# A change to a kernel

A Trainium2 kernel in raw Bass. Each change is traced through the code before it is run; then its result is given, and at the end why.

## The inputs

From the reference program:

~~~python
D_MODEL = 2048
BATCH = 1
SEQ = 256
DEPTH = 1
CHUNK = 64
Q_BLOCK = 128
D_PLE = 256
EPS = 1e-6
POOL_WIDTH = D_MODEL // 2
POOL_WINDOWS = (2, 4, 8, 16)
POOL_GROUPS = len(POOL_WINDOWS)
POOL_GROUP_WIDTH = POOL_WIDTH // POOL_GROUPS
V_HEAD = 128
MLA_HEADS = (D_MODEL // 2) // V_HEAD
MLA_WIDTH = MLA_HEADS * V_HEAD
QK_NOPE = 128
QK_ROPE = 64
QK_HEAD = QK_NOPE + QK_ROPE
Q_LORA = 512
KV_LORA = 512
ROPE_THETA = 10000.0
MIX_WIDTH = POOL_WIDTH + MLA_WIDTH
IN_COLS = POOL_WIDTH + Q_LORA + KV_LORA + QK_ROPE
PEER_HEADS = 8
PEER_NKEYS = 128
PEER_EXPERTS = PEER_NKEYS * PEER_NKEYS
PEER_DKEY = 256
PEER_HALF = PEER_DKEY // 2
PEER_TOPK = 16
PEER_TOK_BLOCK = 128
N_ATT_HEADS = 8
HEAD_DIM = 128
ATT_WIDTH = N_ATT_HEADS * HEAD_DIM
MOBA_BLOCK = 256
MOBA_TOPK = 3
Q_CHUNK = 128
N_SGU_GROUPS = 8
SGU_GROUP_DIM = 128
SGU_WIDTH = N_SGU_GROUPS * SGU_GROUP_DIM
SGU_CHUNK = 128
IN_WIDTH = 4 * ATT_WIDTH + 3 * SGU_WIDTH + 2 * D_MODEL
NEG_INF = -1e30
def setup_inputs(seed=0):
    out = dict(first_inputs(seed))
    for name, value in second_inputs(seed + 1).items():
        if name != "x":
            out[name + "_2"] = value
    return out
def setup_inputs(seed=0):
    import zlib
    import numpy as np
    out = dict(_drawn_inputs(seed))
    spreads = {}
    factors = {'mix_norm_gain': 3.028,
     'q_lat_gain': 8.0,
     'kv_lat_gain': 6.671,
     'q_norm_gain': 8.0,
     'k_norm_gain': 7.377,
     'ple_norm_gain': 193.078,
     'norm_g_2': 8.0,
     'q_norm_g_2': 34.932,
     'k_norm_g_2': 90.876,
     'sgu_norm_g_2': 24.292,
     'b_spatial_2': 9.861,
     'ffn_norm_gain': 4.114}
    for name, (base, spread) in spreads.items():
        noise = np.random.default_rng([zlib.crc32(name.encode()), seed]).standard_normal(out[name].shape)
        drawn = base * np.exp(spread * noise) if base else spread * noise
        out[name] = __import__('jax').numpy.asarray(drawn.astype(out[name].dtype))
    for name, factor in factors.items():
        out[name] = (out[name] * factor).astype(out[name].dtype)
    return out
~~~

## The kernel

This version passes the check below. Parts that the changes do not touch are left out, as marked.

~~~python
from contextlib import ExitStack
import numpy as np
import concourse.bass as bass
from concourse import mybir
F32, F32R = mybir.dt.float32, mybir.dt.float32r
I32, U32 = mybir.dt.int32, mybir.dt.uint32
ALU, ACT = mybir.AluOpType, mybir.ActivationFunctionType
AX = mybir.AxisListType.X
S = 256
NT = 2
D = 2048
DK = 16
EPS = 1e-6
POOL_W, POOL_WINDOWS = 1024, (2, 4, 8, 16)
NH, QN, QR, LORA = 8, 128, 64, 512
QH = QN + QR
CHUNK = 64
NKEYS = 128
AW = 1024
CW = 2048
NC = 512
RAW = 4
SPL = 2
GR = 8
UNITS = 16
LAG = 2
DIAGS = 8
TAIL = UNITS - LAG
ROW_ORDER = [(kind, unit, j) for p in range(UNITS) for j in range(16) for kind, unit in (("u", p + LAG), ("v", p)) if unit < UNITS]
ROW_AT = {what: n for n, what in enumerate(ROW_ORDER)}
EARLY = 2
SCHEDULE = (["d", "", "", "d", "", "", "", "d", "", "d", "", "s", "s"],
            ["dr", "r", "dr", "r", "r", "dr", "r", "dr", "r", "r", "sr", "r", "s"],
            ["dr", "r", "dr", "r", "r", "dr", "r", "dr", "r", "r", "sr", "r", "s"],
            ["p"] + ["r"] * 12)
NEG = -1e30
Z_W = D + QR
RSTD = 0
KEYS = 41
C_IN, C_ROPE, C_POOL, C_UQ, C_UKV, C_OUT, C_KEYS, C_PQ, C_PROJ, C_GATE, C_IN2, C_MERGE, C_OUT2, CHUNKS = (
    0, 16, 17, 18, 21, 25, 41, 42, 58, 60, 76, 132, 180, 196)
B_IN, B_ROPE, B_UQ, B_UKV, B_POOL, B_OUT, B_PQ, B_PROJ, B_GATE, B_IN2, B_MERGE, B_OUT2 = (
    0, 4, 5, 8, 12, 16, 20, 24, 28, 32, 46, 62)
E_MIX, E_FFN, E_PLE, E_NORM2, E_MERGED = range(5)
COLS, _at = {}, 0
for _n, _w in (("mix", 16), ("ffn", 16), ("ple", 16), ("norm2", 16), ("pool_scale", 8), ("q_lat", 4), ("kv_lat", 4),
               ("b_spatial", 8), ("q_nope", 1), ("k_nope", 1)):
    COLS[_n] = _at
    _at += _w
N_COLS = _at
ROWS, _at = {}, 0
for _n, _w in (("q_norm", QH), ("k_norm", QH), ("q_norm2", 128), ("k_norm2", 128), ("sgu", 128), ("inv_freq", 32),
               ("iota", 16)):
    ROWS[_n] = _at
    _at += _w
N_ROWS = _at
GAINS = {E_MIX: COLS["mix"], E_FFN: COLS["ffn"], E_PLE: COLS["ple"], E_NORM2: COLS["norm2"], E_MERGED: None}
SIGNALS = (
    "hi_done", "lo_done", "used", "evac0", "evac1", "consts",
    "turned", "turned_hi", "turned_lo", "squared", "mean_ok", "root_ok", "rstd_ok", "angle_ok", "sin_ok",
    "lat_T", "lat_hi", "lat_lo", "lat_sq", "lat_mean", "lat_root",
    "pool_mm", "pool_hi", "pool_lo", "ypool_mm", "ypool_hi", "ypool_lo",
    "head_sq", "head_mean", "head_root", "heads_ok", "head_T", "head_put_v", "head_put_a",
    "score_mm", "score_masked", "score_max", "score_exp", "prob_ok", "prob_T", "prob_put_v", "prob_put_a",
    "pv_mm", "pv_hi", "pv_lo",
    "proj_mm", "query_T", "query_hi", "query_lo", "query_mm", "query_out", "pT_hi", "pT_lo", "chosen", "early_used",
    "idx1_ok", "u_used", "v_used", "tail_used", "gate_in", "gate_exp", "act_ok", "w_ok", "diag_ok", "peer_in", "emb_ok",
    "grp_sq", "grp_mean", "grp_root", "grp_ok", "silu_a", "head2_T", "head2_put_v", "head2_put_a",
    "score2_mm", "score2_masked", "score2_max", "score2_exp", "prob2_ok", "prob2_T", "prob2_put_v", "prob2_put_a",
    "pv2_mm", "pv2_out", "att_T", "att_hi", "att_lo", "ws_ok",
    "gelu_ok", "sgu_sq", "sgu_ok", "silu_b", "sgu_mm", "sgu_out", "sgu_gated", "sgu_T", "sgu_hi", "sgu_lo",
    "merged_ok", "v_step",
    "load_x", "load_cols", "load_rows", "load_pos", "load_pool_op", "load_p", "load_ffn", "load_ws", "load_out",
)
def build(nc, x, cols, rows, positions, ffn_gain, pool_op, p_t, w_spatial_t, weights, expert_u, expert_v, out):
    with ExitStack() as ctx:
        def sb(name, shape, dt=F32):
            return ctx.enter_context(nc.sbuf_tensor(name, shape, dt))
        def placed():
            return -(-nc.sbuf_base // 32) * 32
        def over(name, base, at, shape, dt=F32R):
            return nc.alloc_sbuf_tensor_at(name, [128] + shape, dt, offset=base + 4 * at)
        sem = {n: ctx.enter_context(nc.semaphore(n)) for n in SIGNALS}
        landed = [ctx.enter_context(nc.semaphore(f"landed{r}")) for r in range(RAW)]
        row_in = [ctx.enter_context(nc.semaphore(f"row_in{r}")) for r in range(GR)]
        early_in = [ctx.enter_context(nc.semaphore(f"early_in{r}")) for r in range(2)]
        raw = sb("raw", [128, RAW, CW])
        whi = sb("whi", [128, SPL, CW], F32R)
        wlo = sb("wlo", [128, SPL, CW], F32R)
        xT_at = placed()
        xT = sb("xT", [128, 2, DK * S], F32R)
        h = sb("h", [128, NT, D])
        W_at = placed()
        W = sb("W", [128, 20736])
        colv = sb("colv", [128, N_COLS])
        rowv = sb("rowv", [128, N_ROWS])
        ident = sb("ident", [128, 128])
        mask = sb("mask", [128, 2, 256])
        tmp = sb("tmp", [128, 1024])
        pos = sb("pos", [128, NT], I32)
        trig = sb("trig", [128, 2, NT, 32])
# ... lines 102 to 105 left out
        ps = ctx.enter_context(nc.psum_tensor("ps", [128, 8, 512], F32))
        def w(at, *shape):
            n = int(np.prod(shape))
            v = W[:, at:at + n]
            if len(shape) == 2:
                v = v.rearrange("p (a b) -> p a b", a=shape[0])
            elif len(shape) == 3:
                v = v.rearrange("p (a b c) -> p a b c", a=shape[0], b=shape[1])
            return v
        def row(name, n):
            return rowv[:, ROWS[name]:ROWS[name] + n]
        def heads(ap, n):
            return ap.rearrange("p (h d) -> p h d", h=n)
        def per_head(ap, n, d):
            return ap.unsqueeze(2).broadcast_to([128, n, d])
        def per_dim(ap, n, d):
            return ap.unsqueeze(1).broadcast_to([128, n, d])
        def two(ap, g):
            return ap[:, 2 * g:2 * g + 2, :].rearrange("p k s -> p (k s)")
        xh = xT[:, 0, :].rearrange("p (k s) -> p k s", k=DK)
        xl = xT[:, 1, :].rearrange("p (k s) -> p k s", k=DK)
        POOL_OP = w(15488, 2, 4, 256)
# ... lines 128 to 137 left out
        KH, KL = over("KH", W_at, 16384, [CW]), over("KL", W_at, 18432, [CW])
# ... lines 139 to 154 left out
        B = w(0, NT, 7 * AW)
# ... lines 156 to 162 left out
        def part2(t, s, n=1):
            return B[:, t, s * AW:(s + n) * AW]
        o2 = [part2(0, 0), part2(1, 0)]
        def split_into(c):
            return (KH[:, :], KL[:, :]) if c == C_KEYS else (whi[:, c % SPL, :], wlo[:, c % SPL, :])
        def banks_of(b):
            return 2 * (b % 2)
        def evac_of(b):
            return sem[f"evac{b % 2}"], b // 2 + 1
        class Topk:
            def __init__(self, nh, at):
                self.nh = nh
                def piece(size, *shape):
                    nonlocal at
                    at += nh * size
                    v = tmp[:, at - nh * size:at]
                    if len(shape) == 2:
                        return v.rearrange("p (h a b) -> p h a b", a=shape[0], b=shape[1])
                    return v.rearrange("p (h a) -> p h a", h=nh)
                self.cand = piece(256, 16, 16)
                self.best, best_u, self.best_f = (piece(32, 2, 16) for _ in range(3))
# ... lines 184 to 191 left out
        def sync_program(sp):
            for t in range(NT):
                sp.dma_start(h[:, t, :], x[t * 128:(t + 1) * 128, :]).then_inc(sem["load_x"], 16)
            for c in range(CHUNKS):
                if c >= RAW:
                    sp.wait_ge(sem["used"], c - RAW + 1)
                sp.dma_start(raw[:, c % RAW, :], weights[c]).then_inc(landed[c % RAW], 16)
        def gpsimd_program(g):
            g.memset(tmp[:, 0:128], 1.0).then_inc(sem["consts"], 1)
            g.wait_ge(sem["consts"], 1)
            g.affine_select(out=ident[:, :], in_=tmp[:, 0:128], compare_op=ALU.is_equal, fill=0.0, base=0,
                            pattern=[[-1, 128]], channel_multiplier=1).then_inc(sem["consts"], 1)
            g.memset(mask[:, :, :], 0.0).then_inc(sem["consts"], 1)
            g.wait_ge(sem["consts"], 3)
            g.memset(mask[0:CHUNK, 0, 128 + CHUNK:256], NEG).then_inc(sem["consts"], 1)
            g.affine_select(out=mask[:, 1, 128:256], in_=mask[:, 1, 128:256], compare_op=ALU.is_ge, fill=NEG, base=0,
                            pattern=[[-1, 128]], channel_multiplier=1).then_inc(sem["consts"], 1)
            def gather(dst, table, t, c, signal):
                g.indirect_dma_start(dst, None, table[:, :],
                                     bass.IndirectOffsetOnAxis(idx[:, t, c:c + 1], 0)).then_inc(signal, 16)
            for r in range(EARLY * 16):
                g.wait_ge(sem["chosen"], 1)
                if r >= 2:
                    g.wait_ge(sem["early_used"], r - 1)
                gather(early[r % 2], expert_u, 0, r, early_in[r % 2])
            g.wait_ge(sem["early_used"], EARLY * 16)
            g.wait_ge(sem["pT_lo"], 1)
            g.wait_ge(sem["query_out"], 8)
            g.wait_ge(evac_of(B_PROJ + 3)[0], evac_of(B_PROJ + 3)[1])
            g.wait_ge(evac_of(B_PROJ + 2)[0], evac_of(B_PROJ + 2)[1])
            g.wait_ge(sem["chosen"], 4)
            for n, (kind, unit, j) in enumerate(ROW_ORDER):
                if n >= GR:
                    kind0, unit0, j0 = ROW_ORDER[n - GR]
                    if kind0 == "u":
                        g.wait_ge(sem["u_used"], 16 * (unit0 - LAG) + j0 + 1)
                    else:
                        g.wait_ge(sem["v_used"], 16 * unit0 + j0 + 1)
                        if unit0 >= TAIL:
                            g.wait_ge(sem["tail_used"], 16 * (unit0 - TAIL) + j0 + 1)
                if kind == "u" and unit >= NH and j == 0:
                    g.wait_ge(sem["idx1_ok"], unit - NH + 1)
                t, c = unit // NH, 16 * (unit % NH) + j
                gather(slots[n % GR], expert_u if kind == "u" else expert_v, t, c, row_in[n % GR])
            g.wait_ge(sem["load_ws"], 16)
            g.affine_select(out=heads(wsT, 8), in_=heads(wsT, 8), compare_op=ALU.is_ge, fill=0.0, base=0,
                            pattern=[[0, 8], [1, 128]], channel_multiplier=-1).then_inc(sem["ws_ok"], 1)
        def tensor_program(pe):
            def matmul3(o, a, b, start, stop):
                pe.matmul(o, a[0], b[0], start=start, stop=False)
                pe.matmul(o, a[0], b[1], start=False, stop=False)
                return pe.matmul(o, a[1], b[0], start=False, stop=stop)
            def block_step(b, c, qn, n_q, q0=0, cols_n=NC, lhs=None):
                lh, ll = lhs or (xh, xl)
                if qn == 0 and b >= 2:
                    pe.wait_ge(evac_of(b - 2)[0], evac_of(b - 2)[1])
                pe.wait_ge(sem["lo_done"], c + 1)
                hi, lo = whi[:, c % SPL, :], wlo[:, c % SPL, :]
                nk = 4 if cols_n == NC else DK
                for k in range(nk):
                    for t in range(NT):
                        s = slice(t * 128, (t + 1) * 128)
                        cs = slice(k * cols_n, (k + 1) * cols_n)
                        ks = q0 + qn * 4 + k
                        m = matmul3(ps[:, banks_of(b) + t, 0:cols_n], (lh[:, ks, s], ll[:, ks, s]), (hi[:, cs], lo[:, cs]),
                                    start=(qn == 0 and k == 0), stop=(qn == n_q - 1 and k == nk - 1))
                m.then_inc(sem["used"], 1)
            def block(b, c, n_q, **kw):
                for qn in range(n_q):
                    block_step(b, c + qn, qn, n_q, **kw)
            def turn(bank, src, g, signal):
                for k in range(2):
                    for t in range(NT):
                        m = pe.transpose(ps[:, bank, (2 * k + t) * 128:(2 * k + t + 1) * 128], src(t, 2 * g + k), ident[:, :])
                m.then_inc(signal, 1)
            def h_of(t, k):
                return h[:, t, k * 128:(k + 1) * 128]
            def entry(e, part, src=h_of):
                for g in (2 * part, 2 * part + 1):
                    if g >= 4:
                        pe.wait_ge(sem["turned_lo"], 8 * e + g - 3)
                    turn(4 + g % 4, src, g, sem["turned"])
            def entry_ready(e, part):
                pe.wait_ge(sem["turned_lo"], 8 * e + 2 * part + 2)
            pe.wait_ge(sem["consts"], 2)
            pe.wait_ge(sem["load_x"], 32)
            entry(E_MIX, 0)
            entry(E_MIX, 1)
            entry_ready(E_MIX, 0)
            block_step(B_IN, 0, 0, 4)
            entry(E_MIX, 2)
            entry_ready(E_MIX, 1)
            block_step(B_IN, 1, 1, 4)
            entry(E_MIX, 3)
            entry_ready(E_MIX, 2)
            block_step(B_IN, 2, 2, 4)
            entry_ready(E_MIX, 3)
            block_step(B_IN, 3, 3, 4)
            for n in range(1, 4):
                block(B_IN + n, C_IN + 4 * n, 4)
            block(B_ROPE, C_ROPE, 1, cols_n=QR)
            pe.wait_ge(sem["squared"], 2)
            pe.wait_ge(evac_of(B_IN + 3)[0], evac_of(B_IN + 3)[1])
            pe.wait_ge(evac_of(B_IN + 2)[0], evac_of(B_IN + 2)[1])
            for g in range(4):
                turn(4 + g, lambda t, k: z[:, t, POOL_W + k * 128:POOL_W + (k + 1) * 128], g, sem["lat_T"])
            pe.wait_ge(sem["load_pool_op"], 16)
            for k in range(8):
# ... lines 300 to 307 left out
            pe.wait_ge(sem["pool_lo"], 8)
            pe.wait_ge(sem["lo_done"], C_POOL + 1)
            phi, plo = whi[:, C_POOL % SPL, :], wlo[:, C_POOL % SPL, :]
            for k in range(8):
                b = 4 + k % 4
# ... lines 313 to 320 left out
            pe.wait_ge(sem["ypool_lo"], 8)
            pe.transpose(ps[:, 4, 0:128], ident[:, :], ident[:, :]).then_inc(sem["used"], 1)
            for n in range(3):
                block(B_UQ + n, C_UQ + n, 1, q0=8)
            for n in range(4):
                block(B_UKV + n, C_UKV + n, 1, q0=12)
            def pool_step(i):
                block_step(B_POOL + i // 2, C_OUT + i, i % 2, 2)
# ... lines 329 to 343 left out
            for t in range(NT):
                keys, qs = (t + 1) * 128, slice(t * 128, (t + 1) * 128)
                for g in range(4):
                    b, n = 6 + g % 2, 4 * t + g
                    if n >= 2:
                        pe.wait_ge(sem["score_masked"], n - 1)
                    for j in range(2):
                        k = 4 * (g // 2) + g % 2 + 2 * j
                        o = ps[:, b, j * keys:(j + 1) * keys]
                        pe.matmul(o, qT[:, k * S:(k + 1) * S][:, qs], kT[:, k * S:k * S + keys], start=True, stop=False)
                        r = slice(64 * (k % 2), 64 * (k % 2) + 64)
                        at = (k // 2) * S
                        m = pe.matmul(o, qrT[r, at:at + S][:, qs], krT[r, at:at + keys], start=False, stop=True)
                    m.then_inc(sem["score_mm"], 1)
                    if g % 2:
# ... lines 359 to 383 left out
            for n in range(4):
                block_step(B_OUT + n, C_OUT + 8 + 2 * n, 0, 2, q0=8)
                if n:
                    pe.wait_ge(evac_of(B_OUT + n - 1)[0], evac_of(B_OUT + n - 1)[1])
                    entry(E_FFN, n - 1)
                block_step(B_OUT + n, C_OUT + 9 + 2 * n, 1, 2, q0=8)
            pe.wait_ge(sem["lo_done"], C_KEYS + 1)
            pe.wait_ge(sem["turned_lo"], 8 * E_FFN + 5)
            pe.transpose(ps[:, 4, 0:128], ident[:, :], ident[:, :]).then_inc(sem["used"], 1)
            def query_step(i):
                if i == 0:
                    entry_ready(E_FFN, 0)
                if i < 3:
                    entry_ready(E_FFN, i)
                if i == 3:
                    entry_ready(E_FFN, 3)
                block_step(B_PQ + i // 4, C_PQ + i, i % 4, 4)
                if i == 1:
                    pe.wait_ge(evac_of(B_OUT + 3)[0], evac_of(B_OUT + 3)[1])
                    entry(E_FFN, 3)
            def query_turn(n):
                pe.wait_ge(evac_of(B_PQ + n)[0], evac_of(B_PQ + n)[1])
                if n == 0:
                    pe.wait_ge(sem["squared"], 4)
                else:
                    pe.wait_ge(sem["query_lo"], 2 * n)
                for g in range(2):
                    turn(4 + g, lambda t, k: qb[:, t, k * 128:(k + 1) * 128], g, sem["query_T"])
            def query_scores(n):
                pe.wait_ge(sem["query_lo"], 2 * n + 2)
                for t in range(NT):
                    if n:
                        pe.wait_ge(sem["query_out"], 2 * n - 1 + t)
                    for k in range(4):
                        s = slice(t * 128, (t + 1) * 128)
                        c = slice((4 * n + k) * 128, (4 * n + k + 1) * 128)
                        m = matmul3(ps[:, 6 + t, k * 128:(k + 1) * 128], (qh[:, k, s], ql[:, k, s]), (KH[:, c], KL[:, c]), start=True, stop=True)
                    m.then_inc(sem["query_mm"], 1)
# ... lines 422 to 431 left out
            for c in range(2):
                pe.wait_ge(sem["lo_done"], C_PROJ + c + 1)
                hi, lo = whi[:, (C_PROJ + c) % SPL, :], wlo[:, (C_PROJ + c) % SPL, :]
                for n in range(2):
                    b = B_PROJ + 2 * c + n
                    pe.wait_ge(evac_of(b - 2)[0], evac_of(b - 2)[1])
                    for t in range(NT):
                        for k in range(2):
                            cs = slice((n * 2 + k) * NC, (n * 2 + k + 1) * NC)
                            m = matmul3(ps[:, banks_of(b) + t, :], (pTh[:, k, t * 128:(t + 1) * 128], pTl[:, k, t * 128:(t + 1) * 128]),
                                        (hi[:, cs], lo[:, cs]), start=(k == 0), stop=(k == 1))
                    m.then_inc(sem["proj_mm"] if n == 0 else sem["used"], 1)
            pe.wait_ge(sem["query_out"], 8)
            pe.wait_ge(sem["query_lo"], 8)
# ... lines 446 to 475 left out
            def in2_step(i):
                if i < 4:
                    entry_ready(E_NORM2, i)
                block_step(B_IN2 + i // 4, C_IN2 + i, i % 4, 4)
                if i == 1:
                    pe.wait_ge(sem["emb_ok"], 4)
                    entry(E_NORM2, 3)
# ... lines 483 to 561 left out
                    b = 6 + g
                    if t:
                        pe.wait_ge(sem["sgu_out"], 4 * (g + 1))
                    else:
                        pe.wait_ge(sem["att_lo"], 3 + g)
                    for j in range(4):
                        k = 4 * g + j
                        m = pe.matmul(ps[:, b, j * 128:(j + 1) * 128], wsT[:, k * 128:(k + 1) * 128], part2(t, 5)[:, k * 128:(k + 1) * 128],
                                      start=True, stop=True)
                    m.then_inc(sem["sgu_mm"], 1)
                    merge_step(0, i)
                    i += 1
            pe.wait_ge(sem["sgu_gated"], 2)
            for g in range(4):
                turn(4 + g, lambda t, k: part2(t, 4)[:, k * 128:(k + 1) * 128], g, sem["sgu_T"])
            for i in range(8, 12):
                merge_step(0, i)
            for n in range(1, 4):
                for i in range(12):
                    merge_step(n, i)
                    if n == 3 and i == 10:
                        pe.wait_ge(sem["merged_ok"], 2)
                        pe.wait_ge(sem["sgu_lo"], 4)
                        entry(E_MERGED, 0, lambda t, k: merged[:, t, k * 128:(k + 1) * 128])
                    if n == 3 and i == 11:
                        pe.wait_ge(sem["merged_ok"], 6)
                        entry(E_MERGED, 1, lambda t, k: merged[:, t, k * 128:(k + 1) * 128])
                        entry(E_MERGED, 2, lambda t, k: merged[:, t, k * 128:(k + 1) * 128])
            for n in range(4):
                for qn in range(4):
                    if n == 0:
                        entry_ready(E_MERGED, qn)
                    block_step(B_OUT2 + n, C_OUT2 + 4 * n + qn, qn, 4)
                    if n == 0 and qn == 1:
                        pe.wait_ge(sem["merged_ok"], 8)
                        entry(E_MERGED, 3, lambda t, k: merged[:, t, k * 128:(k + 1) * 128])
        def scalar_program(a):
            def load(name, dst, src):
                a.dma_start(dst, src).then_inc(sem["load_" + name], 16)
            def split(c):
                a.wait_ge(landed[c % RAW], 16 * (c // RAW + 1))
                if c >= SPL and c != C_KEYS:
                    a.wait_ge(sem["used"], c - SPL + 1)
                a.activation(split_into(c)[0], raw[:, c % RAW, :], ACT.Copy).then_inc(sem["hi_done"], 1)
            def entry(e, part, used):
                a.wait_ge(sem["used"], used)
                for g in (2 * part, 2 * part + 1):
                    bank = ps[:, 4 + g % 4, :]
                    a.wait_ge(sem["turned"], 8 * e + g + 1)
                    if GAINS[e] is None:
                        a.activation(two(xh, g), bank, ACT.Copy).then_inc(sem["turned_hi"], 1)
                        continue
                    for k in range(2):
                        kk = GAINS[e] + 2 * g + k
                        m = a.activation(xh[:, 2 * g + k, :], bank[:, k * S:(k + 1) * S], ACT.Copy, scale=colv[:, kk:kk + 1])
                    m.then_inc(sem["turned_hi"], 1)
            def square_rows(e, t):
                if t == 0:
                    a.wait_ge(sem["turned_lo"], 8 * e + 8)
                if t:
                    a.wait_ge(sem["squared"], 2 * e + 1)
                a.activation(junk, h[:, t, :], ACT.Square, accum_out=st[:, RSTD + t:RSTD + t + 1]).then_inc(sem["squared"], 1)
            def root(n_mean, ap, mean, done):
                a.wait_ge(sem[mean], n_mean)
                a.activation(ap, ap, ACT.Sqrt).then_inc(sem[done], 1)
            load("cols", colv[:, :], cols)
            load("rows", rowv[:, :], rows.broadcast_to([128, N_ROWS]))
            load("pos", pos[:, :], positions)
            load("pool_op", W[:, 15488:15488 + 2048], pool_op)
            a.wait_ge(sem["load_cols"], 16)
            entry(E_MIX, 0, 0)
            split(0)
            entry(E_MIX, 1, 0)
            split(1)
            entry(E_MIX, 2, 0)
            split(2)
            entry(E_MIX, 3, 0)
            square_rows(E_MIX, 0)
            split(3)
            square_rows(E_MIX, 1)
            split(4)
            root(1, st[:, RSTD:RSTD + NT], "mean_ok", "root_ok")
            for c in range(5, 9):
                split(c)
            a.wait_ge(sem["angle_ok"], 1)
            a.activation(trig[:, :, :, :], trig[:, :, :, :], ACT.Sin).then_inc(sem["sin_ok"], 1)
            for c in range(9, 18):
                split(c)
            a.wait_ge(sem["used"], C_ROPE + 1)
            for g in range(4):
                a.wait_ge(sem["lat_T"], g + 1)
# ... lines 653 to 676 left out
            def squares(rows_, n, ss):
                for k in range(NH):
                    m = a.activation(junk[:, k * n:(k + 1) * n], rows_[:, k, 0:n], ACT.Square, accum_out=ss[:, k:k + 1])
                return m
            a.wait_ge(sem["ypool_lo"], 8)
            for t in range(NT):
# ... lines 683 to 700 left out
            puts = ([(qT, g, COLS["q_nope"]) for g in (1, 3)] + [(kT, g, COLS["k_nope"]) for g in (1, 3)] + [(qrT, 1, None), (krT, 1, None)])
            a.wait_ge(sem["used"], C_OUT)
            for (dst, g, gain), n in zip(puts, (2, 4, 6, 8, 10, 12)):
                a.wait_ge(sem["head_T"], n)
                s = 1.0 if gain is None else colv[:, gain:gain + 1]
                a.activation(dst[:, g * 512:(g + 1) * 512], ps[:, 4 + g % 4, :], ACT.Copy, scale=s).then_inc(sem["head_put_a"], 1)
            def exps(t, p, scale, mx, sums, n, max_ok, done):
                a.wait_ge(sem[max_ok], n)
                for k in range(NH):
                    m = a.activation(p[:, k, :], p[:, k, :], ACT.Exp, bias=mx[:, k:k + 1], scale=scale, accum_out=sums[:, k:k + 1])
                m.then_inc(sem[done], 1)
# ... lines 712 to 715 left out
            for k in range(0, NH, 2):
                a.wait_ge(sem["prob_T"], k + 1)
                a.activation(pT[:, k, :], ps[:, 4 + k % 4, 0:384], ACT.Copy).then_inc(sem["prob_put_a"], 1)
            a.wait_ge(sem["used"], C_UKV + 4)
            for g in range(NH // 2):
                a.wait_ge(sem["pv_mm"], g + 1)
# ... lines 722 to 730 left out
            def query_step(i):
                split(43 + i)
                if i == 1:
                    entry(E_FFN, 3, C_KEYS + 1)
                    square_rows(E_FFN, 0)
                if i == 2:
# ... lines 737 to 740 left out
                if i % 4 == 3:
                    b = B_PQ + i // 4
                    a.wait_ge(sem["used"], C_PQ + i + 1)
                    if i > 3:
                        a.wait_ge(sem["query_T"], 2 * (i // 4))
                    for t in range(NT):
                        m = a.activation(qb[:, t, :], ps[:, banks_of(b) + t, :], ACT.Copy, scale=st[:, RSTD + t:RSTD + t + 1])
                    m.then_inc(evac_of(b)[0], 1)
            def query_turn(n):
                for g in range(2):
                    a.wait_ge(sem["query_T"], 2 * n + g + 1)
                    if n:
                        a.wait_ge(sem["query_mm"], 2 * n)
                    a.activation(two(qh, g), ps[:, 4 + g, :], ACT.Copy).then_inc(sem["query_hi"], 1)
            def query_scores(n):
                for t in range(NT):
                    a.wait_ge(sem["query_mm"], 2 * n + t + 1)
                    if t == 0 and n >= 2:
                        a.wait_ge(sem["chosen"], n - 1)
                    dst = s1[:, n * NC:(n + 1) * NC] if t else s0[n % 2]
                    a.activation(dst, ps[:, 6 + t, :], ACT.Copy).then_inc(sem["query_out"], 1)
# ... lines 762 to 773 left out
            for c in range(2):
                for n in range(2):
                    b = B_PROJ + 2 * c + n
                    a.wait_ge(*((sem["proj_mm"], c + 1) if n == 0 else (sem["used"], C_PROJ + c + 1)))
                    if b == B_PROJ:
                        a.wait_ge(sem["query_mm"], 8)
                    for t in range(NT):
                        m = a.activation(proj[:, t, (2 * c + n) * NC:(2 * c + n + 1) * NC], ps[:, banks_of(b) + t, :], ACT.Copy)
                    m.then_inc(evac_of(b)[0], 1)
            def gate_exps(t):
                a.wait_ge(sem["gate_in"], t + 1)
                a.activation(gate[:, t, :], gate[:, t, :], ACT.Exp).then_inc(sem["gate_exp"], 1)
            def gelu_unit(unit):
                t, c = unit // NH, 16 * (unit % NH)
                if unit < LAG:
                    a.wait_ge(sem["early_used"], 16 * (unit + 1))
                else:
                    a.wait_ge(sem["u_used"], 16 * (unit - LAG + 1))
                a.activation(act[:, t, c:c + 16], act[:, t, c:c + 16], ACT.Gelu_apprx_tanh).then_inc(sem["act_ok"], 1)
# ... lines 793 to 811 left out
            def sigmoids(b, last, sg_free, n):
                a.wait_ge(sem["used"], last + 1)
                if n:
                    a.wait_ge(sg_free, n)
                for t in range(NT):
                    m = a.activation(sg[:, t, :], ps[:, banks_of(b) + t, :], ACT.Sigmoid, scale=st[:, RSTD + t:RSTD + t + 1])
                m.then_inc(evac_of(b)[0], 1)
            for n in range(4):
# ... lines 820 to 835 left out
            def in2_step(i):
                split(C_IN2 + i + 1)
                if i == 1:
                    entry(E_NORM2, 3, C_IN2)
                    square_rows(E_NORM2, 0)
                if i == 2:
                    square_rows(E_NORM2, 1)
                if i == 3:
                    root(4, st[:, RSTD:RSTD + NT], "mean_ok", "root_ok")
            def group_squares(ap, signal):
                a.activation(junk[:, 0:AW], ap, ACT.Square).then_inc(sem[signal], 1)
# ... lines 847 to 885 left out
            def merge_step(n, i):
                c, b = C_MERGE + 12 * n + i, B_MERGE + 4 * n
                split(c + 1)
                if i == 3:
                    a.wait_ge(sem["rstd_ok"], 4)
                    sigmoids(b, c, sem["merged_ok"], 2 * n)
                if i == 9:
                    sigmoids(b + 2, c, *evac_of(b + 1))
# ... lines 894 to 903 left out
                root(5 + t, st[:, 32:40], "grp_mean", "grp_root")
                merge_step(0, 2 + t)
            for t in range(NT):
                a.activation(part2(t, 6), part2(t, 6), ACT.Silu).then_inc(sem["silu_b"], 1)
            for i in range(4, 8):
                merge_step(0, i)
            a.wait_ge(sem["pv2_mm"], 4)
            for g in range(4):
                a.wait_ge(sem["sgu_T"], g + 1)
                a.activation(two(sTh, g), ps[:, 4 + g, :], ACT.Copy).then_inc(sem["sgu_hi"], 1)
            for i in range(8, 12):
                merge_step(0, i)
            for n in range(1, 4):
                for i in range(12):
                    merge_step(n, i)
                    if n == 3 and i == 10:
                        entry(E_MERGED, 0, C_MERGE + 48 - 2)
                    if n == 3 and i == 11:
                        entry(E_MERGED, 1, C_MERGE + 48 - 2)
                        entry(E_MERGED, 2, C_MERGE + 48 - 2)
            for n in range(4):
                for qn in range(4):
                    c = C_OUT2 + 4 * n + qn
                    if c + 1 < CHUNKS:
                        split(c + 1)
                    if n == 0 and qn == 1:
                        entry(E_MERGED, 3, C_OUT2)
                a.wait_ge(*evac_of(B_OUT2 + n))
                for t in range(NT):
                    a.dma_start(out[t * 128:(t + 1) * 128, n * NC:(n + 1) * NC], h[:, t, n * NC:(n + 1) * NC]).then_inc(sem["load_out"], 16)
            a.wait_ge(sem["load_out"], 16 * 4 * NT)
        def vector_program(v):
            steps = [0]
            def own(ins):
                ins.then_inc(sem["v_step"], 1)
                steps[0] += 1
                return steps[0]
            def settled(n=None):
                v.wait_ge(sem["v_step"], n or steps[0])
            def split(c):
                hi, lo = split_into(c)
                v.wait_ge(sem["hi_done"], c + 1)
                v.tensor_tensor(lo, raw[:, c % RAW, :], hi.bitcast(F32), ALU.subtract).then_inc(sem["lo_done"], 1)
            def entry(e, part):
                for g in (2 * part, 2 * part + 1):
                    bank = ps[:, 4 + g % 4, :]
                    v.wait_ge(sem["turned_hi"], 8 * e + g + 1)
                    if GAINS[e] is None:
                        v.tensor_tensor(two(xl, g), bank, two(xh, g).bitcast(F32), ALU.subtract).then_inc(sem["turned_lo"], 1)
                        continue
                    for k in range(2):
                        kk = GAINS[e] + 2 * g + k
                        m = v.scalar_tensor_tensor(xl[:, 2 * g + k, :], bank[:, k * S:(k + 1) * S], colv[:, kk:kk + 1],
                                                   xh[:, 2 * g + k, :].bitcast(F32), ALU.mult, ALU.subtract)
                    m.then_inc(sem["turned_lo"], 1)
            def row_rstd(e):
                ss = st[:, RSTD:RSTD + NT]
                v.wait_ge(sem["squared"], 2 * e + 2)
                v.tensor_scalar(ss, ss, 1.0 / D, EPS, ALU.mult, ALU.add).then_inc(sem["mean_ok"], 1)
                v.wait_ge(sem["root_ok"], e + 1)
                v.reciprocal(ss, ss).then_inc(sem["rstd_ok"], 1)
                v.wait_ge(sem["rstd_ok"], e + 1)
            def scaled_out(b, c, dst, scale, cols_n=NC):
                v.wait_ge(sem["used"], c + 1)
                for t in range(NT):
                    m = v.tensor_scalar(dst(t), ps[:, banks_of(b) + t, 0:cols_n], st[:, scale + t:scale + t + 1], None, ALU.mult)
                m.then_inc(evac_of(b)[0], 1)
            def residual_in(b, c, at):
                v.wait_ge(sem["used"], c + 1)
                for t in range(NT):
                    m = v.tensor_tensor(h[:, t, at], ps[:, banks_of(b) + t, :], h[:, t, at], ALU.add)
                m.then_inc(evac_of(b)[0], 1)
            def angles():
                TWO_PI = 2 * np.pi
                C1 = 6.28125
                C2 = float(np.float32(np.round((TWO_PI - C1) * 2 ** 19) / 2 ** 19))
                C3 = float(TWO_PI - C1 - C2)
                ang, turns = tmp[:, 256:320].rearrange("p (t f) -> p t f", t=NT), tmp[:, 320:384].rearrange("p (t f) -> p t f", t=NT)
                v.wait_ge(sem["load_pos"], 16)
                own(v.tensor_copy(st[:, 8:8 + NT], pos[:, :]))
                settled()
                v.wait_ge(sem["load_rows"], 16)
                for t in range(NT):
                    own(v.tensor_scalar(ang[:, t, :], row("inv_freq", 32), st[:, 8 + t:9 + t], None, ALU.mult))
                settled()
# ... lines 989 to 1021 left out
            split(17)
            scaled_out(B_ROPE, C_ROPE, lambda t: z[:, t, D:Z_W], RSTD, cols_n=QR)
            for g in range(4):
                v.wait_ge(sem["lat_hi"], g + 1)
# ... lines 1026 to 1070 left out
            def head_rstd(ss, n, n_mean, sums, mean, rooted):
                v.wait_ge(sem[sums], n_mean)
                v.tensor_scalar(ss, ss, 1.0 / n, EPS, ALU.mult, ALU.add).then_inc(sem[mean], 1)
                v.wait_ge(sem[rooted], n_mean)
                own(v.reciprocal(ss, ss))
                settled()
            v.wait_ge(sem["sin_ok"], 1)
            for t in range(NT):
# ... lines 1079 to 1103 left out
                split(27 + 2 * t)
                residual_in(B_POOL + t, C_OUT + 1 + 2 * t, slice(t * NC, (t + 1) * NC))
            puts = ([(qT, g, COLS["q_nope"]) for g in (0, 2)] + [(kT, g, COLS["k_nope"]) for g in (0, 2)] + [(qrT, 0, None), (krT, 0, None)])
            for (dst, g, gain), n in zip(puts, (1, 3, 5, 7, 9, 11)):
# ... lines 1108 to 1113 left out
            def masked_scores(t, p, which, scale, between, mm, masked, done, maxed):
# ... lines 1115 to 1127 left out
                v.tensor_scalar(mx, mx, -scale, None, ALU.mult).then_inc(sem[maxed], 1)
            v.wait_ge(sem["consts"], 5)
            for t in range(NT):
                def pool_steps(i):
                    split(30 + 2 * t + i)
                    if i:
                        residual_in(B_POOL + 2 + t, C_OUT + 5 + 2 * t, slice((2 + t) * NC, (3 + t) * NC))
                masked_scores(t, prob[t], 0, QH ** -0.5, pool_steps, "score_mm", "score_masked", None, "score_max")
            for t in range(NT):
# ... lines 1137 to 1148 left out
            for n in range(4):
# ... lines 1150 to 1152 left out
                split(35 + 2 * n)
                residual_in(B_OUT + n, C_OUT + 9 + 2 * n, slice(n * NC, (n + 1) * NC))
            split(42)
            def query_step(i):
                split(43 + i)
                if i == 1:
                    entry(E_FFN, 3)
                if i == 3:
                    row_rstd(E_FFN)
            def query_turn(n):
                for g in range(2):
                    v.wait_ge(sem["query_hi"], 2 * n + g + 1)
                    v.tensor_tensor(two(ql, g), ps[:, 4 + g, :], two(qh, g).bitcast(F32), ALU.subtract).then_inc(sem["query_lo"], 1)
# ... lines 1166 to 1174 left out
            def top16(sets, between):
                last = [steps[0]] * len(sets)
                todo = [lambda s_, o, i: v.max(o[:, 0:8], s_),
                        lambda s_, o, i: v.max_index(i[:, 0:8], o[:, 0:8], s_),
                        lambda s_, o, i: v.match_replace(s_, o[:, 0:8], s_, -3.0e38),
                        lambda s_, o, i: v.max(o[:, 8:16], s_),
                        lambda s_, o, i: v.max_index(i[:, 8:16], o[:, 8:16], s_)]
                for do in todo:
                    between()
                    for n, (s_, o, i) in enumerate(sets):
                        settled(last[n])
                        last[n] = own(do(s_, o, i))
            def best_keys(tk, scores, best, best_f, between):
                top16([(scores[:, k, j, :], best[:, k, j, :], tk.best_u[:, k, j, :]) for k in range(tk.nh) for j in range(2)], between)
                settled()
                own(v.tensor_copy(best_f, tk.best_u))
# ... lines 1191 to 1220 left out
            def early_dots():
                for r in range(EARLY * 16):
                    slot = early[r % 2]
                    v.wait_ge(early_in[r % 2], 16 * (r // 2 + 1))
                    v.tensor_tensor_reduce(slot, slot, xn[:, 0, :], 1.0, 0.0, ALU.mult, ALU.add, act[:, 0, r:r + 1]).then_inc(sem["early_used"], 1)
                    yield
            def at_step(n):
# ... lines 1228 to 1230 left out
                def go():
                    for what in next(todo):
                        if what == "d":
                            query_step(next(query))
                        elif what == "s":
                            if turns:
                                query_turn(turns.pop())
                        elif what == "p":
                            split(C_PROJ + 1)
                        else:
                            next(early_row, None)
                return go
            early_row = early_dots()
            for n in range(4):
# ... lines 1245 to 1251 left out
            def nothing():
                pass
            best1v = best1.rearrange("p (n a b) -> p n a b", n=NH, a=2)
            best1_fv = best1_f.rearrange("p (n a b) -> p n a b", n=NH, a=2)
            def keys_later(n):
                best_keys(one_head, s1[:, n * 256:(n + 1) * 256].rearrange("p (h a b) -> p h a b", h=1, a=2),
                          best1v[:, n:n + 1], best1_fv[:, n:n + 1], nothing)
            def experts_later(n):
                best_experts(one_head, best1v[:, n:n + 1], best1_fv[:, n:n + 1], idx[:, 1, n * 16:(n + 1) * 16].unsqueeze(1),
                             gate[:, 1, n * 16:(n + 1) * 16], nothing, sem["idx1_ok"])
            def gates_in(t):
                g3 = heads(gate[:, t, :], NH)
                settled()
                own(v.tensor_copy(st[:, 72:80].unsqueeze(2), g3[:, :, 0:1]))
                settled()
                v.tensor_tensor(g3, g3, per_head(st[:, 72:80], NH, 16), ALU.subtract).then_inc(sem["gate_in"], 1)
            def gates_out(t):
                g3 = heads(gate[:, t, :], NH)
                v.wait_ge(sem["gate_exp"], t + 1)
                own(v.tensor_reduce(st[:, 56:64], g3, AX, ALU.add))
                settled()
                own(v.reciprocal(st[:, 56:64], st[:, 56:64]))
                settled()
                own(v.tensor_tensor(g3, g3, per_head(st[:, 56:64], NH, 16), ALU.mult))
                settled()
            def unit_weights(unit):
                t, cs = unit // NH, slice(16 * (unit % NH), 16 * (unit % NH) + 16)
                v.wait_ge(sem["act_ok"], unit + 1)
                v.tensor_tensor(act[:, t, cs], act[:, t, cs], gate[:, t, cs], ALU.mult).then_inc(sem["w_ok"], 1)
            def peer_in(t, bank, b):
                cs = slice(b * NC, (b + 1) * NC)
                v.tensor_tensor(h[:, t, cs], ps[:, bank + b, :], h[:, t, cs], ALU.add).then_inc(sem["peer_in"], 1)
            split(60)
            split(61)
# ... lines 1286 to 1334 left out
            for n in range(4):
                for qn in range(4):
# ... lines 1337 to 1342 left out
                    if n == 3 and qn:
                        entry(E_NORM2, qn - 1)
                cs = slice(n * NC, (n + 1) * NC)
                v.wait_ge(*evac_of(B_GATE + n))
                for t in range(NT):
                    own(v.tensor_tensor(sg[:, t, :], sg[:, t, :], proj[:, t, cs], ALU.mult))
                settled()
                for t in range(NT):
                    m = v.tensor_tensor(h[:, t, cs], h[:, t, cs], sg[:, t, :], ALU.add)
                m.then_inc(sem["emb_ok"], 1)
            def in2_step(i):
                split(C_IN2 + i + 1)
                if i == 1:
                    entry(E_NORM2, 3)
                if i == 3:
                    row_rstd(E_NORM2)
                if i % 4 == 3:
                    n = i // 4
                    scaled_out(B_IN2 + n, C_IN2 + i, lambda t: B[:, t, n * NC:(n + 1) * NC], RSTD)
            def group_norm(ap, gain, ss, n, sums, n_sums, done):
                v.wait_ge(sem[sums], n_sums)
                own(v.tensor_reduce(ss, heads(junk[:, 0:AW], 8), AX, ALU.add))
                settled()
                v.tensor_scalar(ss, ss, 1.0 / 128, EPS, ALU.mult, ALU.add).then_inc(sem["grp_mean"], 1)
                v.wait_ge(sem["grp_root"], n)
                own(v.reciprocal(ss, ss))
                settled()
                own(v.tensor_tensor(heads(ap, 8), heads(ap, 8), per_head(ss, 8, 128), ALU.mult))
                settled()
                v.tensor_tensor(heads(ap, 8), heads(ap, 8), per_dim(row(gain, 128), 8, 128), ALU.mult).then_inc(sem[done], 1)
# ... lines 1373 to 1403 left out
            for t in range(NT):
                for g in range(2):
                    v.wait_ge(sem["pv2_mm"], 2 * t + g + 1)
                    for j in range(4):
                        k = 4 * g + j
                        s = slice(k * 128, (k + 1) * 128)
                        v.scalar_tensor_tensor(o2[t][:, s], ps[:, 6 + g, j * 128:(j + 1) * 128], st[:, 48 + 8 * t + k:49 + 8 * t + k],
                                               part2(t, 3)[:, s], ALU.mult, ALU.mult).then_inc(sem["pv2_out"], 1)
# ... lines 1412 to 1417 left out
            def merge_step(n, i):
                c, b = C_MERGE + 12 * n + i, B_MERGE + 4 * n
                cs = slice(n * NC, (n + 1) * NC)
                split(c + 1)
                if i == 5:
                    v.wait_ge(sem["used"], c + 1)
                    v.wait_ge(*evac_of(b))
                    for t in range(NT):
                        m = v.tensor_tensor(merged[:, t, cs], ps[:, banks_of(b + 1) + t, :], sg[:, t, :], ALU.mult)
                    m.then_inc(evac_of(b + 1)[0], 1)
                if i == 11:
                    v.wait_ge(sem["used"], c + 1)
                    v.wait_ge(*evac_of(b + 2))
                    v.wait_ge(*evac_of(b + 1))
                    own(v.tensor_tensor(sg[:, 0, :], ps[:, banks_of(b + 3), :], sg[:, 0, :], ALU.mult))
                    v.tensor_tensor(sg[:, 1, :], ps[:, banks_of(b + 3) + 1, :], sg[:, 1, :], ALU.mult).then_inc(evac_of(b + 3)[0], 1)
                    settled()
                    v.wait_ge(*evac_of(b + 3))
                    for t in range(NT):
                        v.tensor_tensor(merged[:, t, cs], merged[:, t, cs], sg[:, t, :], ALU.add).then_inc(sem["merged_ok"], 1)
            merge_step(0, 0)
            merge_step(0, 1)
# ... lines 1440 to 1443 left out
            for t in range(NT):
                for g in range(2):
                    v.wait_ge(sem["sgu_mm"], 2 * t + g + 1)
                    for j in range(4):
                        k = 4 * g + j
                        s = slice(k * 128, (k + 1) * 128)
                        bs = colv[:, COLS["b_spatial"] + k:COLS["b_spatial"] + k + 1]
                        v.scalar_tensor_tensor(part2(t, 4)[:, s], ps[:, 6 + g, j * 128:(j + 1) * 128], bs, part2(t, 4)[:, s],
# ... lines 1452 to 1470 left out
            for n in range(4):
                for qn in range(4):
                    c = C_OUT2 + 4 * n + qn
                    if c + 1 < CHUNKS:
                        split(c + 1)
                    if n == 0 and qn == 1:
                        entry(E_MERGED, 3)
                residual_in(B_OUT2 + n, C_OUT2 + 4 * n + 3, slice(n * NC, (n + 1) * NC))
        sync_program(nc.sync)
        gpsimd_program(nc.gpsimd)
# ... lines 1481 to 1483 left out
def blocks_of(wt):
    K, N = wt.shape
    return wt.reshape(K // 512, 4, 128, N // NC, NC).transpose(3, 0, 2, 1, 4).reshape(-1, 128, CW)
def kernel(**inputs):
    import concourse.bacc as bacc
# ... lines 1489 to 1505 left out
    def col(v):
        return v.reshape(-1, 128).T
    cols = np.concatenate([col(a["mix_norm_gain"]), col(a["ffn_norm_gain"]), col(a["ple_norm_gain"]), col(a["norm_g_2"]), col(a["pool_scale"]),
                           col(a["q_lat_gain"]), col(a["kv_lat_gain"]), a["b_spatial_2"].T,
# ... lines 1510 to 1527 left out
    aps = {k: nc.dram_tensor("in_" + k, v.shape, mybir.dt.from_np(v.dtype), kind="ExternalInput").ap() for k, v in arrays.items()}
    out = nc.dram_tensor("out", (S, D), F32, kind="ExternalOutput").ap()
# ... lines 1530 to 1533 left out
~~~

## The check

Each version is built for the chip and then run in the instruction-level simulator with its race detector on. The run must end, and the outputs must be finite and agree with the reference within bounds. A version can fail by a data race, a semaphore race, a deadlock, NaN or inf, wrong values, a read of memory that it has not written, or a refusal by the build. The simulator fills memory that was never written with NaN and refuses most reads of bytes that still belong to an earlier tile.

## Change 1, to the kernel above

~~~diff
--- before.py
+++ after.py
@@ -41,6 +41,9 @@
     0, 16, 17, 18, 21, 25, 41, 42, 58, 60, 76, 132, 180, 196)
 B_IN, B_ROPE, B_UQ, B_UKV, B_POOL, B_OUT, B_PQ, B_PROJ, B_GATE, B_IN2, B_MERGE, B_OUT2 = (
     0, 4, 5, 8, 12, 16, 20, 24, 28, 32, 46, 62)
+OTHER_CHUNKS = (C_POOL, C_KEYS, C_PROJ, C_PROJ + 1)
+SPLIT_BEFORE = [c - 2 * SPL if c - SPL == C_KEYS else c - SPL for c in range(CHUNKS)]
+HI_USED = [sum(b not in OTHER_CHUNKS for b in range(c + 1)) for c in range(CHUNKS)]
 E_MIX, E_FFN, E_PLE, E_NORM2, E_MERGED = range(5)
 COLS, _at = {}, 0
 for _n, _w in (("mix", 16), ("ffn", 16), ("ple", 16), ("norm2", 16), ("pool_scale", 8), ("q_lat", 4), ("kv_lat", 4),
@@ -56,7 +59,7 @@
 N_ROWS = _at
 GAINS = {E_MIX: COLS["mix"], E_FFN: COLS["ffn"], E_PLE: COLS["ple"], E_NORM2: COLS["norm2"], E_MERGED: None}
 SIGNALS = (
-    "hi_done", "lo_done", "used", "evac0", "evac1", "consts",
+    "hi_done", "lo_done", "hi_used", "used", "evac0", "evac1", "consts",
     "turned", "turned_hi", "turned_lo", "squared", "mean_ok", "root_ok", "rstd_ok", "angle_ok", "sin_ok",
     "lat_T", "lat_hi", "lat_lo", "lat_sq", "lat_mean", "lat_root",
     "pool_mm", "pool_hi", "pool_lo", "ypool_mm", "ypool_hi", "ypool_lo",
@@ -245,16 +248,22 @@
                 lh, ll = lhs or (xh, xl)
                 if qn == 0 and b >= 2:
                     pe.wait_ge(evac_of(b - 2)[0], evac_of(b - 2)[1])
-                pe.wait_ge(sem["lo_done"], c + 1)
                 hi, lo = whi[:, c % SPL, :], wlo[:, c % SPL, :]
                 nk = 4 if cols_n == NC else DK
+                def product(k, t, x, w_, start, stop):
+                    s = slice(t * 128, (t + 1) * 128)
+                    cs = slice(k * cols_n, (k + 1) * cols_n)
+                    return pe.matmul(ps[:, banks_of(b) + t, 0:cols_n], x[:, q0 + qn * 4 + k, s], w_[:, cs], start=start, stop=stop)
+                pe.wait_ge(sem["hi_done"], c + 1)
                 for k in range(nk):
                     for t in range(NT):
-                        s = slice(t * 128, (t + 1) * 128)
-                        cs = slice(k * cols_n, (k + 1) * cols_n)
-                        ks = q0 + qn * 4 + k
-                        m = matmul3(ps[:, banks_of(b) + t, 0:cols_n], (lh[:, ks, s], ll[:, ks, s]), (hi[:, cs], lo[:, cs]),
-                                    start=(qn == 0 and k == 0), stop=(qn == n_q - 1 and k == nk - 1))
+                        product(k, t, lh, hi, qn == 0 and k == 0, False)
+                        m = product(k, t, ll, hi, False, False)
+                m.then_inc(sem["hi_used"], 1)
+                pe.wait_ge(sem["lo_done"], c + 1)
+                for k in range(nk):
+                    for t in range(NT):
+                        m = product(k, t, lh, lo, False, qn == n_q - 1 and k == nk - 1)
                 m.then_inc(sem["used"], 1)
             def block(b, c, n_q, **kw):
                 for qn in range(n_q):
@@ -601,7 +610,10 @@
             def split(c):
                 a.wait_ge(landed[c % RAW], 16 * (c // RAW + 1))
                 if c >= SPL and c != C_KEYS:
-                    a.wait_ge(sem["used"], c - SPL + 1)
+                    if SPLIT_BEFORE[c] in OTHER_CHUNKS:
+                        a.wait_ge(sem["used"], SPLIT_BEFORE[c] + 1)
+                    else:
+                        a.wait_ge(sem["hi_used"], HI_USED[SPLIT_BEFORE[c]])
                 a.activation(split_into(c)[0], raw[:, c % RAW, :], ACT.Copy).then_inc(sem["hi_done"], 1)
             def entry(e, part, used):
                 a.wait_ge(sem["used"], used)
@@ -943,6 +955,8 @@
             def split(c):
                 hi, lo = split_into(c)
                 v.wait_ge(sem["hi_done"], c + 1)
+                if c >= SPL and c != C_KEYS:
+                    v.wait_ge(sem["used"], SPLIT_BEFORE[c] + 1)
                 v.tensor_tensor(lo, raw[:, c % RAW, :], hi.bitcast(F32), ALU.subtract).then_inc(sem["lo_done"], 1)
             def entry(e, part):
                 for g in (2 * part, 2 * part + 1):
~~~

### Trace

1. The diff, hunk by hunk.
 - Constants: `OTHER_CHUNKS` = (17, 41, 58, 59). `SPLIT_BEFORE[c]` = c-2, except 39 for c = 43. `HI_USED[c]` counts the chunks 0..c outside `OTHER_CHUNKS`.
 - `SIGNALS`: one new semaphore, `hi_used`.
 - `block_step` (PE): the products are regrouped. lh·hi and ll·hi come first after `hi_done`, then `hi_used` is incremented. lh·lo follows after `lo_done`, then `used` is incremented. Banks are `banks_of(b)+t`.
 - Scalar `split`: the wait before overwriting `whi[:, c % 2]` changes from `used` to `hi_used`, except where the prior chunk is in `OTHER_CHUNKS`.
 - Vector `split`: adds a wait on `used` before writing `wlo[:, c % 2]`.

2. Constants by hand. HI_USED[0]=1, HI_USED[5]=6, HI_USED[16]=17, HI_USED[17]=17, HI_USED[18]=18, HI_USED[40]=40, HI_USED[42]=41.
 c=19 has prior chunk 17, so it waits `used` ≥ 18, the identity transpose that PE issues after the pool products. c=20 waits `hi_used` ≥ 18, which is chunk 18. c=43 lands in slot 1, and because chunk 41 goes to KH/KL the last occupant was chunk 39. SPLIT_BEFORE gives 39. c=60 and c=61 have priors 58 and 59 and use `used`. The counts agree with one `hi_used` per `block_step`.

3. PSUM accumulation. For bank `banks_of(b)+t`, `start` is true only for lh·hi at qn=0, k=0, and that is the first write to the bank in the block. Every later product has start=False, and the two values of t sit in different banks. The skill's PSUM page says the first matmul clears the bits of the bank and the rest accumulate, so the regrouping yields the same sum up to rounding. `stop` falls on the last lh·lo for each t. With cols_n=64, nk=16 and ks runs 0..15, as before. Operand shapes and dtypes are those of the former calls.

4. Does PE read a half too early? The first group reads whi[c%2], which scalar writes before `hi_done` ≥ c+1. The first group also reads ll, which used to sit behind `lo_done`. For entries, `entry_ready` waits for `turned_lo`. For B_UQ, PE has passed `ypool_lo` ≥ 8. The vector lines around the latents (1026 to 1070) are partly left out, so the exact position of `lat_lo` is not visible. Nothing printed contradicts it.

5. wlo reuse. Vector split(c) writes wlo[c%2], and its last PE reader is chunk c-2's lh·lo. `v.wait_ge(sem["used"], SPLIT_BEFORE[c] + 1)` is c-1 for ordinary c, which only arrives after that group. This closes the hazard that the weaker scalar wait would have opened on wlo.

6. raw reuse. Sync reloads raw[c%4] after `used` ≥ c-3, that is, after chunk c-4. Its `used` follows PE's wait on `lo_done` ≥ c-3, so both readers of raw have finished. Closed.

7. Does scalar later rely on the dropped `used` to overwrite xh while lh·lo is still reading it? `entry` keeps its own explicit wait: E_FFN part 3 has 42, E_NORM2 part 3 has 76, E_MERGED has 178. Its `turned` wait also follows all preceding PE products in program order. MATMULs complete in program order per the Trainium skill's TensorE page, so this holds.

8. whi has a second reader besides PE. Vector's split(c) executes `v.tensor_tensor(lo, raw[:, c % RAW, :], hi.bitcast(F32), ALU.subtract)` with hi = whi[:, c%2]. Is that read finished before scalar writes chunk c+2 into the same slot?
 Before the change, scalar waited `used` ≥ c+1. PE raises that only after `lo_done` ≥ c+1, which vector's subtract raises on completion.
 After it, scalar waits `hi_used` ≥ HI_USED[c]. PE attaches that to the last ll·hi product, which needed `hi_done` ≥ c+1 and stands ahead of the `lo_done` wait for chunk c. The guaranteed part is only `lo_done` ≥ c, from the preceding chunk.

9. Is another edge closing it early on? For split(2), scalar first passes `entry(E_MIX, 2, 0)`, waiting on `turned` ≥ 5. PE issues that transpose after the whole of block_step chunk 0, including its `lo_done` ≥ 1. Ordered. split(3) is ordered the same way through `entry(E_MIX, 3, 0)` and chunk 1. For split(4) to split(6), the waits on `turned_lo` and `mean_ok` may help, but the vector order there is left out.

10. The run `for c in range(5, 9): split(c)` has no other wait between its trips. Take c=7:
 - scalar waits landed[3] ≥ 32, whose load needs `used` ≥ 4, then `hi_used` ≥ HI_USED[5] = 6, and writes whi slot 1;
 - PE raises `hi_used` to 6 after chunk 5's hi group, which needs `hi_done` ≥ 6 and chunk 4 complete (`lo_done` ≥ 5);
 - vector's split(5) reads whi slot 1 after `hi_done` ≥ 6 and the new `used` ≥ 4, and raises `lo_done` to 6.
 No edge leads from that read to scalar's write. Could the earlier `mean_ok` cover it? No: scalar's split(5) is issued after root waits `mean_ok` ≥ 1, and vector's split(5) needs that split's `hi_done`. The read therefore lies after `mean_ok`, whatever the omitted lines say. The vector wait added in its split protects wlo, not this read.

11. The same gap returns at c=8 against the read of chunk 6, and over long runs such as the second entry's blocks and the merge chunks. If vector falls behind, it would subtract the hi of chunk c+2 from the raw of chunk c and make a wrong lo. That would be a consequence of the same unordered pair.

12. Deadlock check. Vector split(c) needs `used` ≥ c-1, whose `lo_done` ≥ c-1 comes from an earlier vector split. The former chain through `hi_done` demanded at least as much. Scalar waits are weaker than before. No cycle appears.

13. Weighing. Accumulation, counts, wlo and raw all hold. The write of whi by scalar split(7) against vector split(5)'s read has no ordering edge on any schedule, so the race detector is expected to report it before values matter. The forecast is a data race on whi.

Verdict before the run: it fails with a data race (chance of passing: 4 in 100).

### Result

The version failed with a data race.

~~~text
RaceCondition: Single-core race (core 0)
WRITE(whi) without proper synchronization with prior op READ(whi) which is DVE instruction #26, but this WRITE is only synchronized with DVE instructions through #22.
Prior Instruction I-11755 : DVE TensorTensor wait:S[used]>=4 out=[dt.float32r@wlo_set+2048:[[4096, 128], [1, 2048]]] in=[dt.float32@raw_set+2048:[[8192, 128], [1, 2048]], dt.float32@whi_set+2048:[[4096, 128], [1, 2048]]] op=AluOpType.subtract  update:S[lo_done]++1
Current Instruction I-10086 : ACT Activation wait:S[hi_used]>=6 out=[dt.float32r@whi_set+2048:[[4096, 128], [1, 2048]]] in=[dt.float32@raw_set+6144:[[8192, 128], [1, 2048]], 0, 1, 0] func=ActivationFunctionType.Copy  update:S[hi_done]++1
~~~

## Trying a fix

Step 10 found it: the ACT write waiting `hi_used` ≥ 6 is scalar split(7); the DVE read waiting `used` ≥ 4, instruction #26, is vector split(5), unordered beyond #22. Scalar needs `lo_done` ≥ `SPLIT_BEFORE[c] + 1` beside `hi_used`; the `used` branch already implies it.

~~~diff
--- before.py
+++ after.py
@@ -615,4 +615,5 @@
                     else:
                         a.wait_ge(sem["hi_used"], HI_USED[SPLIT_BEFORE[c]])
+                        a.wait_ge(sem["lo_done"], SPLIT_BEFORE[c] + 1)
                 a.activation(split_into(c)[0], raw[:, c % RAW, :], ACT.Copy).then_inc(sem["hi_done"], 1)
             def entry(e, part, used):
~~~

For split(7) the new wait is `lo_done` ≥ 6, raised when vector split(5) completes, so the read precedes the write. The former `used` wait already demanded that count, so no cycle should appear; for chunk 43 the count is 40, below the former chain. PE's lh·lo group may still run, but it reads wlo, not whi. The remaining risk is a left-out scalar line that relied on `used`, or a left-out lhs wait; both look unlikely, so a pass is expected. Chance of passing: 87 in 100.

The patched version passed the check.

The patched version passed the simulator's check; it was not run on a chip. The wait cures the fault and covers every chunk that takes the `hi_used` branch. For ordinary c it gives up only scalar's freedom to run ahead of vector's subtract two chunks back; scalar still need not wait for that chunk's lh·lo group. The forecast's view of left-out lines was a guess that the pass bears out.

## Why change 1 failed

A freed slot needs every reader's completion. That rule comes from the code and the message. Before the change, `used` carried vector's read as well as PE's, because PE raised it only after its `lo_done` wait for the same chunk; `hi_used` is raised ahead of that wait. The Trainium skill's architecture page calls unsynchronised access by independent engines a real hazard, so a chip could compute a wrong lo when vector lags (not run).

The trace in hindsight. The forecast of a data race was right, by the true cause. Step 8 found the second reader of whi, and step 10 decided the case with the exact pair that the message names; both hold. One count is wrong: step 7 gives 178 for all of E_MERGED, but `entry(E_MERGED, 3, C_OUT2)` gives 180 for part 3; parts 0 to 2 have 178. The conclusion of step 7 and the verdict do not depend on it.

Step 4 left the position of `lat_lo` open, and step 9 left split(4) to split(6) open, both over left-out lines; neither carried the verdict. The pass of the patched version agrees, in the simulator, with step 4 and with the accumulation, wlo, raw and deadlock closings of steps 3, 5, 6 and 12. The later repetitions in step 11 are likely but not named by the message.

To carry over. When a change frees a buffer on an earlier signal from one consumer, list every engine that reads the buffer and check that the waits ahead of the overwrite together still imply that each read has completed.
